# A change to a kernel

A Trainium2 kernel in raw Bass. Each change is traced through the code before it is run; then its result is given, and at the end why.

## The inputs

From the reference program:

~~~python
D_MODEL = 1024
BATCH = 1
SEQ = 512
DEPTH = 1
HEAD_DIM = 64
D_MIX = D_MODEL
RG_WIDTH = 3 * D_MIX // 8
HG_WIDTH = 3 * D_MIX // 8
SC_WIDTH = D_MIX - RG_WIDTH - HG_WIDTH
RG_HEADS = RG_WIDTH // HEAD_DIM
HG_HEADS = HG_WIDTH // HEAD_DIM
RG_CONV = 4
SC_CONV = 3
FFN_CONV = 3
RG_C = 8.0
HG_CHUNK = 64
D_FF = 2816
PLE_DIM = 256
EPS = 1e-6
PROJ_SIZES = [RG_WIDTH, RG_WIDTH,
              HG_WIDTH, HG_WIDTH, HG_WIDTH, HG_WIDTH,
              SC_WIDTH, SC_WIDTH, SC_WIDTH]
N_PROJ = sum(PROJ_SIZES)
PROJ_SPLITS = [int(s) for s in np.cumsum(PROJ_SIZES)[:-1]]
CHUNK = 64
Q_BLOCK = 128
NORM_EPS = 1e-6
MLA_HEADS = 8
MLA_Q_RANK = 384
MLA_KV_RANK = 256
MLA_NOPE = 64
MLA_ROPE = 32
MLA_QK_DIM = MLA_NOPE + MLA_ROPE
MLA_V = 64
ROPE_THETA = 10000.0
FOX_HEADS = 8
FOX_HEAD_DIM = 64
FOX_WIDTH = FOX_HEADS * FOX_HEAD_DIM
SSM_HEADS = 16
SSM_HEAD_DIM = 64
SSM_INNER = SSM_HEADS * SSM_HEAD_DIM
SSM_GROUPS = 2
SSM_STATE = 128
SSM_CONV = 4
N_BRANCH = 3
def setup_inputs(seed=0):
    out = dict(first_inputs(seed))
    for name, value in second_inputs(seed + 1).items():
        if name != "x":
            out[name + "_2"] = value
    return out
def setup_inputs(seed=0):
    import zlib
    import numpy as np
    out = dict(_drawn_inputs(seed))
    spreads = {}
    factors = {'rg_b_r': 8.0,
     'rg_b_i': 8.0,
     'mix_out_gain': 3.052,
     'norm_ffn_gain': 3.954,
     'norm_mix_g_2': 3.354,
     'b_gate_2': 8.0,
     'mla_q_norm_g_2': 8.0,
     'mla_kv_norm_g_2': 8.0,
     'mla_q_gain_2': 8.0,
     'mla_k_gain_2': 8.0,
     'fox_q_gain_2': 8.0,
     'fox_k_gain_2': 8.0,
     'ssm_conv_b_2': 22.966,
     'ssm_D_2': 200.0,
     'ssm_norm_g_2': 18.958,
     'norm_ffn_g_2': 12.221,
     'ffn_conv_b_2': 23.913}
    for name, (base, spread) in spreads.items():
        noise = np.random.default_rng([zlib.crc32(name.encode()), seed]).standard_normal(out[name].shape)
        drawn = base * np.exp(spread * noise) if base else spread * noise
        out[name] = __import__('jax').numpy.asarray(drawn.astype(out[name].dtype))
    for name, factor in factors.items():
        out[name] = (out[name] * factor).astype(out[name].dtype)
    return out
~~~

## The kernel

This version passes the check below. Parts that the changes do not touch are left out, as marked.

~~~python
from contextlib import ExitStack
import numpy as np
import concourse.bass as bass
from concourse import mybir
F32 = mybir.dt.float32
F32R = mybir.dt.float32r
I32 = mybir.dt.int32
ACT = mybir.ActivationFunctionType
ALU = mybir.AluOpType
AX = mybir.AxisListType.X
P = 128
S = 512
NT = S // P
D = 1024
KD = D // P
# ... lines 16 to 18 left out
HD = 64
RG, HG, SC = 3, 3, 2
A_U, A_GATE, B_Q, B_F, B_V, B_G, C_B, C_C, C_V = 0, 3, 6, 9, 12, 15, 18, 20, 22
N_PROJ = 24
EARLY = (0, 1, 2, 6, 7)
PLE = 256
MLA_Q, MLA_KV, ROPE = 384, 256, 32
NOPE, QK = 64, 96
# ... lines 27 to 59 left out
    for tile, name, rows, first in PARAM_ROWS:
# ... lines 61 to 64 left out
def pc(name, first=0):
    return PCOL[name, first]
# ... lines 67 to 81 left out
TILE0, CHUNK0, N_TILES = stage_bases()
# ... lines 83 to 86 left out
LEVELS = 7
def counted(names):
    return {n: i + 1 for i, n in enumerate(names.split())}
SMALL_W = 80
# ... lines 91 to 97 stand in the diff
TWO_PI_PARTS = [6.28125, 0.0019340515136718750, 1.255665914e-06]
PI_BELOW = 3.1415925
ROUNDING = 12582912.0
def inv_freq():
    inv = (1.0 / (np.float32(10000.0) ** (np.arange(0, ROPE, 2, dtype=np.float32) / np.float32(ROPE)))).astype(np.float32)
    return np.ascontiguousarray(np.concatenate([inv, inv])[:, None])
LOG_EXP = "natural_log_exp_and_others"
# ... lines 105 to 111 stand in the diff
STREAMED = ("ffn1", "final", "ffn2")
SQ_BASE = {name: sum(n for m, n in NORMS[:i] if m not in STREAMED) for i, (name, _) in enumerate(NORMS)}
NORM_BASE = {name: sum(n for _, n in NORMS[:i]) for i, (name, _) in enumerate(NORMS)}
X_IN, X_WOUT1, X_DOWN1, X_PLE, X_WOUT2, X_DOWN2 = 0, 8, 16, 24, 32, 40
RG_DVE = counted("u b2 recurrence gated")
RG_ACT = counted("r_sigmoid sigmoids exps beta gelus")
RG_PE = counted("r_gate i_gate")
# ... lines 119 to 121 left out
def build(nc, dram, out):
    ctx = ExitStack()
    with ctx:
        def sem(name):
            return ctx.enter_context(nc.semaphore(name))
# ... lines 127 to 130 left out
            t = nc.alloc_sbuf_tensor_at(name, shape, dt, offset=place["at"])
# ... lines 132 to 135 left out
        WHI = fixed("WHI", [P, 2, WT], F32R)
        WLO = fixed("WLO", [P, 2, WT], F32R)
# ... lines 138 to 140 left out
        ONES = fixed("ONES", [P, P])
# ... lines 142 to 144 left out
        CAUSAL = fixed("CAUSAL", [P, P])
# ... lines 146 to 148 left out
        PRM = fixed("PRM", [P, 5 * P])
        EPSC = fixed("EPSC", [P, 1])
# ... lines 151 to 161 left out
        def at(name, kb, shape, dt=F32):
            return nc.alloc_sbuf_tensor_at(name, shape, dt, offset=arena + int(kb * 1024))
# ... lines 164 to 166 left out
        Z = at("Z", 0, [P, N_PROJ, S])
# ... lines 168 to 220 left out
        YFHI = at("YFHI", 0, [P, 4, S], F32R)
        YFLO = at("YFLO", 8, [P, 4, S], F32R)
        YMHI = at("YMHI", 32, [P, 4, S], F32R)
        YMLO = at("YMLO", 40, [P, 4, S], F32R)
# ... lines 225 to 251 stand in the diff
        RS2 = nc.alloc_sbuf_tensor_at("RS2", [P, 2, S], F32, offset=r_at)
        YS2HI = at("YS2HI", 48, [P, KD, S], F32R)
        YS2LO = at("YS2LO", 64, [P, KD, S], F32R)
        MGHI = at("MGHI", 80, [P, KD, S], F32R)
# ... lines 256 to 260 left out
        fsum_d = nc.dram_tensor("fsum_d", (2, 8, S), F32).ap()
        yshi_d = nc.dram_tensor("yshi_d", (P, KD, S), F32R).ap()
        yslo_d = nc.dram_tensor("yslo_d", (P, KD, S), F32R).ap()
        x_acc, s_signs = sem("x_acc"), sem("s_signs")
        ss_dve, ss_act, ss_pe = sem("ss_dve"), sem("ss_act"), sem("ss_pe")
        s_rows, s_dec, s_spill, s_pos = sem("s_rows"), sem("s_dec"), sem("s_spill"), sem("s_pos")
        s_abc = [sem("s_abc0"), sem("s_abc1")]
# ... lines 268 to 273 stand in the diff
        mp_act, mp_dve, mp_pe = sem("mp_act"), sem("mp_dve"), sem("mp_pe")
        mh_p, mh_sq, mh_free, mh_ms, mh_r, mh_qk, mh_v, mh_va = (sem(f"mh_{x}") for x in "p sq free ms r qk v va".split())
        g_sig, g_mid, g_sum, g_hi, g_lo = (sem(f"g_{x}") for x in "sig mid sum hi lo".split())
        s_oa = sem("s_oa")
        s_reload, s_fcols = sem("s_reload"), sem("s_fcols")
        PS = ctx.enter_context(nc.psum_tensor("PS", [P, 8, S], F32))
        s_raw = [sem("s_raw0"), sem("s_raw1")]
        s_hi, s_lo, s_started = sem("s_hi"), sem("s_lo"), sem("s_started")
        s_chunk, s_bank_free = sem("s_chunk"), sem("s_bank_free")
        n_sq, n_ms, n_r, n_h, n_hi, n_lo = (sem(f"n_{x}") for x in "sq ms r h hi lo".split())
        s_x, n_sum = sem("s_x"), sem("n_sum")
        s_const, s_mask, s_zeroed, s_params, s_pt, s_ptc, s_setup_a, s_setup_v = (
            sem(x) for x in "s_const s_mask s_zeroed s_params s_pt s_ptc s_setup_a s_setup_v".split())
        s_xin, s_xt, s_small = sem("s_xin"), sem("s_xt"), sem("s_small")
        rg_dve, rg_act, rg_pe = sem("rg_dve"), sem("rg_act"), sem("rg_pe")
        sc_done = sem("sc_done")
        hg_act, hg_dve, hg_pe = sem("hg_act"), sem("hg_dve"), sem("hg_pe")
        hn_sq, hn_ps, hn_l, hn_r, hn_g, hn_y, hn_hi, hn_lo = (sem(f"hn_{x}") for x in "sq ps l r g y hi lo".split())
        f_acc, f_tap, f_silu, f_prod, f_hi, f_lo = (sem(f"f_{x}") for x in "acc tap silu prod hi lo".split())
        e_hi, e_lo, e_p, e_pt, e_phi, e_plo, e_pp, e_g = (
            sem(f"e_{x}") for x in "hi lo p pt phi plo pp g".split())
        s_ot, s_oc, s_out = sem("s_ot"), sem("s_oc"), sem("s_out")
        def f32(t):
            return t.bitcast(F32)
        def wtile(tensor, slot, kts, cols, offset=0):
# ... lines 299 to 303 left out
        def _(sp):
            def load(t, slot, kts, cols, src):
                if not isinstance(t, int) or t >= 2:
                    sp.wait_ge(s_lo, t - 1)
                half = kts // 2
# ... lines 309 to 386 left out
            with sp.Fori(0, 2) as i:
                for j in range(2):
                    t, slot = i * 2 + (t0 + j), (t0 + j) % 2
# ... lines 390 to 397 left out
            with sp.Fori(1, 3) as i:
                for pair in range(2):
                    col = sp.snap(i * 512 + (pair * 256 - 512))
                    for j, b in ((0, 0), (1, 1), (2, None), (3, 2), (4, None)):
                        n = t0 + 5 * pair + j
                        t, slot = i * 10 + (n - 10), n % 2
# ... lines 404 to 421 left out
        def _(pool):
# ... lines 423 to 451 left out
            def sum_squares(name, first):
                pool.wait_ge(n_h, NORM_BASE[name])
# ... lines 454 to 466 left out
            pool.dma_start(POSI[NOPE:QK, :], dram["positions_2"].broadcast_to([ROPE, S])).then_inc(s_pos, 16)
# ... lines 468 to 471 left out
            pool.dma_start(fsum_d[0], CUM[32:40, :]).then_inc(s_rows, 16)
            pool.dma_start(fsum_d[1], SMT[32:40, 4, :]).then_inc(s_rows, 16)
# ... lines 474 to 477 left out
            with pool.Fori(0, HEADS // 2) as i:
                for b in range(2):
                    pool.wait_ge(h_dfree, i * 2 + (b + 1))
                    pool.dma_start(ABC[:, b, :], acum_d[bass.ds(i * 2 + b, 1), :].broadcast_to([P, S])).then_inc(s_abc[b], 16)
# ... lines 482 to 509 stand in the diff
            pool.wait_ge(s_spill, 32)
            pool.dma_start(YS2HI[:], yshi_d).then_inc(s_reload, 16)
            pool.dma_start(YS2LO[:], yslo_d).then_inc(s_reload, 16)
            sum_squares("ffn2", X_WOUT2)
        @block.scalar
        def _(act):
            def hi_at(t):
                act.wait_ge(s_raw[t % 2], PER_LOAD * (t // 2 + 1))
                if t:
                    act.wait_ge(s_started, t)
                act.activation(WHI[:, t % 2, :], WRAW[:, t % 2, :], ACT.Copy).then_inc(s_hi, 1)
            def hi_in_loop(i, per, t):
                act.wait_ge(s_raw[t % 2], i * (per // 2 * PER_LOAD) + PER_LOAD * (t // 2 + 1))
                act.wait_ge(s_started, i * per + t)
                act.activation(WHI[:, t % 2, :], WRAW[:, t % 2, :], ACT.Copy).then_inc(s_hi, 1)
            def norm(name, src, ready, scratch, width, to=None):
                use, first, n = NORM_USE[name], NORM_BASE[name], NORM_N[name]
                if first:
                    act.wait_ge(n_h, first)
                    act.wait_ge(n_lo, LO_BEFORE[name])
                act.preload_act_table_set(LOG_EXP)
                for c in range(0 if name in STREAMED else n):
                    act.wait_ge(*ready(c))
                    act.activation(scratch[:, c, :], src(c), ACT.Square).then_inc(n_sq, 1)
                act.wait_ge(n_ms, use + 1)
                act.activation(LNT[:], PS[:, 4, :], ACT.Ln, bias=EPSC[:, 0:1], scale=1.0 / width)
                act.drain()
                act.activation(R[:], LNT[:], ACT.Exp, scale=-0.5).then_inc(n_r, 1)
                if to is not None:
                    for c in range(n):
                        act.wait_ge(n_h, first + c + 1)
                        act.activation(to[:, c, :], scratch[:, c, :], ACT.Copy).then_inc(n_hi, 1)
# ... lines 542 to 556 left out
            def ffn(n):
                t0, c0, tap, first = TILE0[f"up{n}"], CHUNK0[f"up{n}"], FFN_TAP[n][2], (n - 1) * NF
                act.preload_act_table_set(SILU)
                bias = pc("ffn_conv_b_2")
                with act.Fori(0, NF // 2) as i:
                    def newest(c, acc, chunk):
                        act.wait_ge(s_chunk, i * 4 + (c0 + c + 1))
                        act.activation(acc, PS[:, (c0 + c) % 4, :], ACT.Identity,
                                       bias=PRM[:, bass.ds(chunk + bias, 1)] if n == 2 else 0.0,
                                       scale=PRM[:, bass.ds(chunk + tap, 1)]).then_inc(f_acc, 1)
# ... lines 567 to 575 left out
                    for m in range(2):
                        act.wait_ge(f_prod, i * 2 + (first + m + 1))
                        act.activation(FHI[:, bass.ds(i * 2 + m, 1), :], FU[:, m:m + 1, :], ACT.Copy).then_inc(f_hi, 1)
# ... lines 579 to 590 left out
            act.activation(SOFT[:, 0, :], SOFT[:, 0, :], ACT.Exp, scale=-1.0).then_inc(s_setup_a, 1)
            act.wait_ge(n_lo, KD)
            evacuate("proj1", Z, part=(0, 2))
            evacuate("proj1", Z, part=(2, 3))
            act.wait_ge(s_setup_v, 1)
            act.activation(LOWB[:, 0, :], LOWB[:, 1, :], ACT.Exp).then_inc(s_setup_a, 1)
            act.wait_ge(rg_pe, RG_PE["r_gate"])
            for c in range(RG):
# ... lines 599 to 604 stand in the diff
                last = act.activation(IG[:, c, :], PS[:, 4 + c, :], ACT.Sigmoid,
                                      bias=PRM[:, pc("rg_b_i") + c:pc("rg_b_i") + c + 1])
            last.then_inc(rg_act, 1)
            act.drain()
            for c in range(RG):
                act.activation(TH[:, c, :], RR[:, c, :], ACT.Tanh, scale=CNEG[:, 0, c:c + 1])
                act.activation(AD[:, c, :], RR[:, c, :], ACT.Exp, scale=CNEG[:, 0, c:c + 1])
                last = act.activation(Z[:, A_U + c, :], RR[:, c, :], ACT.Exp, scale=CNEG[:, 1, c:c + 1])
            last.then_inc(rg_act, 1)
            evacuate("proj1", Z, part=(4, 5))
            act.wait_ge(rg_dve, RG_DVE["b2"])
# ... lines 616 to 622 stand in the diff
            act.preload_act_table_set(LOG_EXP)
            act.wait_ge(sc_done, 1)
            act.wait_ge(rg_dve, RG_DVE["gated"])
            for k, c in enumerate(EARLY):
                act.activation(Z[:, C_B + k, :], YP[:, c, :], ACT.Square).then_inc(hn_sq, 1)
            act.wait_ge(hn_ps, 1)
            act.activation(Z[:, C_B:C_B + 4, :], PS[:, 4:8, :], ACT.Ln, bias=EPSC[:, 0:1], scale=1.0 / HD)
            act.activation(Z[:, C_B + 4, :], PS[:, 0, :], ACT.Ln, bias=EPSC[:, 0:1], scale=1.0 / HD).then_inc(hn_l, 1)
            act.drain()
            act.activation(Z[:, C_B:C_B + 5, :], Z[:, C_B:C_B + 5, :], ACT.Exp, scale=-0.5).then_inc(hn_r, 1)
            with act.Fori(0, HG) as i:
# ... lines 634 to 637 left out
                act.activation(HVS[:], Z[:, bass.ds(i + B_V, 1), :], ACT.Copy).then_inc(hg_act, 1)
                dve("qk")
                act.activation(HG_[:], HG_[:], ACT.Ln).then_inc(hg_act, 1)
                for b in range(LEVELS):
                    dve(f"d{b}")
                    act.activation(HDD[:, b % 2, :], HDD[:, b % 2, :], ACT.Exp).then_inc(hg_act, 1)
# ... lines 644 to 646 left out
                act.activation(HEGL[:], HG_[:, P - 1:S:P], ACT.Exp).then_inc(hg_act, 1)
# ... lines 648 to 652 left out
                act.activation(YP[:, bass.ds(i + RG, 1), :], PS[:, 3:4, :], ACT.Copy).then_inc(hg_act, 1)
            act.drain()
            for c in range(RG, RG + HG):
                act.activation(SQ1[:, c, :], YP[:, c, :], ACT.Square).then_inc(hn_sq, 1)
            def hi_of(order):
                for k in order:
                    c = (EARLY + (3, 4, 5))[k]
                    act.wait_ge(hn_y, k + 1)
                    act.activation(HHI[:, c, :], YP[:, c, :], ACT.Copy).then_inc(hn_hi, 1)
# ... lines 662 to 665 left out
            act.activation(SQ1[:, RG:RG + HG, :], SQ1[:, RG:RG + HG, :], ACT.Exp, scale=-0.5).then_inc(hn_r, 1)
# ... lines 667 to 670 left out
            for c in range(KD):
                act.wait_ge(s_x, X_DOWN1 + c + 1)
                act.activation(HHI[:, c, :], X[:, c, :], ACT.Copy).then_inc(e_hi, 1)
            act.wait_ge(e_pt, 1)
            act.activation(PHI[:], PS[:, 6:8, :], ACT.Copy).then_inc(e_phi, 1)
            t0, c0 = TILE0["pleproj"], CHUNK0["pleproj"]
            hi_at(t0 + 1)
            for c in range(KD):
                act.wait_ge(s_chunk, c0 + c + 1)
                act.activation(PP[:, c, :], PS[:, (c0 + c) % 4, :], ACT.Copy).then_inc(s_bank_free, 1)
            act.drain().then_inc(e_pp, 1)
            t0, c0 = TILE0["plegate"], CHUNK0["plegate"]
            for c in range(KD):
                if c % 2 == 0:
                    hi_at(t0 + c // 2 + 1)
                act.wait_ge(s_chunk, c0 + c + 1)
                if c >= 2:
                    act.wait_ge(s_x, X_PLE + c - 1)
                act.activation(PG[:, c % 2, :], PS[:, (c0 + c) % 4, :], ACT.Sigmoid).then_inc(s_bank_free, 1)
                act.drain().then_inc(e_g, 1)
            norm("final", lambda c: X[:, c, :], lambda c: (s_x, X_PLE + c + 1), NRM, D)
            norm("mix2", lambda c: X[:, c, :], lambda c: (n_h, NORM_BASE["mix2"]), NRM, D, HHI)
            t, c = TILE0["small"], CHUNK0["small"]
# ... lines 694 to 699 stand in the diff
            act.activation(SMT[0:SMALL_W, 1, :], SMT[0:SMALL_W, 0, :], ACT.Abs)
            act.drain()
            act.activation(SMT[0:SMALL_W, 1, :], SMT[0:SMALL_W, 1, :], ACT.Exp, scale=-1.0)
            act.activation(SMB[64:80, 2:3], SMB[64:80, 2:3], ACT.Exp)
            act.drain().then_inc(ss_act, 1)
            t0, c0 = TILE0["xbc"], CHUNK0["xbc"]
            w, b = pc("ssm_conv_w_2") + 3 * NXBC, pc("ssm_conv_b_2")
            with act.Fori(0, 3) as i:
                for j in range(2):
                    hi_in_loop(i, 2, t0 + j + 1)
                    for m in range(2):
                        c = 2 * j + m
                        bank = (c0 + c) % 4
                        act.wait_ge(s_chunk, i * 4 + (c0 + c + 1))
                        act.activation(XBC[:, bass.ds(i * 4 + c, 1), :], PS[:, bank:bank + 1, :], ACT.Identity,
                                       bias=PRM[:, bass.ds(i * 4 + (b + c), 1)], scale=PRM[:, bass.ds(i * 4 + (w + c), 1)]
                                       ).then_inc(x_acc, 1)
            t0, c0 = TILE0["z"], CHUNK0["z"]
            for c in range(KD):
                if c % 2 == 0:
                    hi_at(t0 + c // 2 + 1)
                if c == 0:
                    act.wait_ge(s_bank_free, 4 + c0)
# ... lines 723 to 728 left out
                act.wait_ge(s_chunk, c0 + c + 1)
                act.activation(ZS[:, c, :], PS[:, (c0 + c) % 4, :], ACT.Silu).then_inc(s_bank_free, 1)
# ... lines 731 to 742 left out
            def attention(at):
                def out_of_bank(u):
                    nk = (u % 4 + 1) * P
                    act.wait_ge(a_t, at(u + 1))
                    if u >= 2:
                        act.wait_ge(a_pv, at(u - 1))
                    act.activation(PT[:, u % 2, 0:nk], PS[:, 4 + u % 2, 0:nk], ACT.Copy).then_inc(a_pt, 1)
                for u in range(8):
                    nk = (u % 4 + 1) * P
                    act.wait_ge(a_mx, at(u + 1))
                    if u >= 2:
                        act.wait_ge(a_t, at(u - 1))
                    act.activation(PR[:, u % 2, 0:nk], PS[:, u % 4, 0:nk], ACT.Exp, bias=NMX[:, 0, u:u + 1],
                                   accum_out=NMX[:, 1, u:u + 1]).then_inc(a_exp, 1)
                    if u:
                        out_of_bank(u - 1)
                out_of_bank(7)
                act.wait_ge(a_o, at(8))
            def heads_out(hi, first):
                for c in range(4):
                    act.wait_ge(o_t, first + c + 1)
                    act.activation(hi[:, c, :], PS[:, 4 + c, :], ACT.Copy).then_inc(o_hi, 1)
                act.wait_ge(o_lo, first + 4)
            t0, c0 = TILE0["foxqk"], CHUNK0["foxqk"]
            with act.Fori(0, 2) as i:
                def root(c):
                    act.wait_ge(q_ms, i * 4 + (c + 1))
                    act.wait_ge(q_done, i * 4 + (c + 1))
                    act.activation(RF[:, c % 2, :], PS[:, 4 + c % 2, :], ACT.Ln, bias=EPSC[:, 0:1], scale=1.0 / HD)
                    act.drain()
                    act.activation(RF[:, c % 2, :], RF[:, c % 2, :], ACT.Exp, scale=-0.5).then_inc(q_r, 1)
                for j in range(2):
                    hi_in_loop(i, 2, t0 + j + 1)
                    for m in range(2):
                        c = 2 * j + m
                        bank = (c0 + c) % 4
                        act.wait_ge(s_chunk, i * 4 + (c0 + c + 1))
                        if c >= 2:
                            act.wait_ge(q_ms, i * 4 + (c - 1))
                        act.activation(SQF[:, c % 2, :], PS[:, bank, :], ACT.Square).then_inc(q_sq, 1)
                        act.activation(QKR[:, bass.ds(i * 4 + c, 1), :], PS[:, bank:bank + 1, :], ACT.Copy
                                       ).then_inc(s_bank_free, 1)
# ... lines 785 to 793 stand in the diff
                    act.activation(VF[:, tc, half * 256:(half + 1) * 256], PS[:, c % 4, 0:256], ACT.Copy
# ... lines 795 to 821 stand in the diff
            with act.Fori(0, 2) as i:
                for j in range(2):
                    def head(k):
                        return i * 4 + (2 * j + k)
                    def root(hh):
                        act.wait_ge(mh_ms, head(hh + 3))
# ... lines 828 to 830 left out
                        act.activation(RS2[0:QK, :, :], RS2[0:QK, :, :], ACT.Exp, scale=-0.5).then_inc(mh_r, 1)
                    hi_in_loop(i, 2, t0 + j + 1)
                    for hh in range(2):
                        act.wait_ge(mh_p, head(hh + 1))
                        act.wait_ge(mh_ms, head(hh + 1))
                        act.activation(SQM[0:QK, 2 * hh, :], PS[0:QK, 2 * hh, :], ACT.Square)
                        act.activation(SQM[0:NOPE, 2 * hh + 1, :], PS[0:NOPE, 2 * hh + 1, :], ACT.Square).then_inc(mh_sq, 1)
                        act.wait_ge(mh_qk, head(hh + 1))
                        act.activation(QR[0:QK, hh, :], PS[0:QK, 2 * hh, :], ACT.Copy)
                        act.activation(KR[0:NOPE, hh, :], PS[0:NOPE, 2 * hh + 1, :], ACT.Copy).then_inc(mh_free, 1)
                    root(0)
                    act.wait_ge(mh_v, i * 2 + (j + 1))
                    act.activation(VA[:, :, bass.ds(i * 2 * P + j * P, P)], PS[:, 7, :].rearrange("p (q n) -> p q n", n=P),
                                   ACT.Copy).then_inc(mh_va, 1)
# ... lines 845 to 850 left out
            with act.Fori(0, 2) as i:
                for pair in range(2):
                    t, c, chunk = t0 + 5 * pair, c0 + 12 * pair, 2 * pair
                    act.wait_ge(g_lo, i * 4 + (chunk + 1))
                    def sigmoids(branch, to, first):
                        for m in range(2):
                            n = c + first + m
                            act.wait_ge(s_chunk, i * 24 + (n + 1))
                            act.activation(to[:, m, :], PS[:, n % 4, :], ACT.Sigmoid,
                                           bias=PRM[:, bass.ds(i * 4 + (gate + branch * KD + chunk + m), 1)]
# ... lines 861 to 882 left out
        def _(dve):
            def lo(t, slot):
                dve.wait_ge(s_hi, t + 1)
                dve.tensor_tensor(WLO[:, slot, :], WRAW[:, slot, :], f32(WHI[:, slot, :]), ALU.subtract
                                  ).then_inc(s_lo, 1)
            def add_lo(to, a, hi_part):
                return dve.tensor_tensor(to, a, f32(hi_part), ALU.subtract)
            def stt(out, in0, scalar, in1, op0=ALU.mult, op1=ALU.mult):
                return dve.scalar_tensor_tensor(out=out, in0=in0, scalar=scalar, in1=in1, op0=op0, op1=op1)
            def norm(name, src, gain, scratch, hi_to=None, lo_to=None, out=None):
                use, n = NORM_USE[name], NORM_N[name]
                dve.wait_ge(n_r, use + 1)
                def low(c):
                    dve.wait_ge(n_hi, LO_BEFORE[name] + c + 1)
                    add_lo(lo_to[:, c, :], scratch[:, c, :], hi_to[:, c, :]).then_inc(n_lo, 1)
                for c in range(n):
                    to = scratch[:, c, :] if out is None else out(c)
                    stt(to, src(c), PRM[:, gain + c:gain + c + 1], R[:]).then_inc(n_h, 1)
                    if lo_to is not None and c:
                        low(c - 1)
                if lo_to is not None:
                    low(n - 1)
# ... lines 905 to 1013 left out
            low = PRM[:, pc("hg_lower_bounds"):pc("hg_lower_bounds") + HG]
# ... lines 1015 to 1246 left out
                    def at(b):
                        return i * 2 + (8 * g + b + 1)
# ... lines 1249 to 1291 left out
            def attend(mask, at, col):
                for u in range(8):
                    scores(mask, u, at)
                    if u >= 3:
                        output(u - 3, at, col)
                for u in (5, 6, 7):
                    output(u, at, col)
            def heads_out(hi, lo_to, first):
                for c in range(4):
                    dve.wait_ge(o_hi, first + c + 1)
                    add_lo(lo_to[:, c, :], PS[:, 4 + c, :], hi[:, c, :]).then_inc(o_lo, 1)
            dve.tensor_scalar(QKG[:, 0:1], QKG[:, 0:1], HD ** -0.5, None, ALU.mult)
            dve.tensor_scalar(QKG[:, 2:3], QKG[:, 2:3], QK ** -0.5, None, ALU.mult)
            dve.drain().then_inc(q_done, 2)
            t0, c0 = TILE0["foxqk"], CHUNK0["foxqk"]
            with dve.Fori(0, 2) as i:
                def scaled(c):
                    qk = QKR[:, bass.ds(i * 4 + c, 1), :]
                    dve.wait_ge(q_r, i * 4 + (c + 1))
                    stt(qk, qk, QKG[:, bass.ds(i, 1)], RF[:, c % 2:c % 2 + 1, :])
                    dve.drain().then_inc(q_done, 1)
                for j in range(2):
                    lo(i * 2 + (t0 + j + 1), (t0 + j + 1) % 2)
                    for c in ((0,) if j == 0 else (1, 2)):
# ... lines 1316 to 1332 stand in the diff
                dve.tensor_scalar(SW[rope, n, half:ROPE], IDENT[rope, NOPE:NOPE + half], QKG[rope, 2 + n:3 + n], None, ALU.mult)
            dve.drain().then_inc(mp_dve, 1)
            ang, cos, n, t = (ANG[rope, k, :] for k in range(4))
            dve.wait_ge(s_pos, 16)
            dve.tensor_copy(ang, POSI[rope, :])
# ... lines 1338 to 1346 left out
            for part in TWO_PI_PARTS:
                stt(ang, n, -part, ang, op1=ALU.add)
                dve.drain()
            dve.tensor_scalar(t, ang, np.pi / 2, -TWO_PI, ALU.is_gt, ALU.mult)
            dve.drain()
            stt(cos, t, np.pi / 2, ang, ALU.add, ALU.add)
            dve.drain()
# ... lines 1354 to 1359 stand in the diff
            dve.wait_ge(mp_pe, MP_PE["kswap"])
            stt(KROT[rope, :], KROT[rope, :], QKG[rope, 3:4], cos)
            dve.tensor_tensor(MR[rope, :], PS[rope, 6, :], SIN[rope, :], ALU.mult)
# ... lines 1363 to 1368 stand in the diff
                for j in range(2):
                    lo(i * 2 + (t0 + j + 1), (t0 + j + 1) % 2)
                    for hh in range(2):
                        n = i * 4 + (2 * j + hh)
                        to_q, to_k = (lambda rows_, t=t: t[rows_, bass.ds(n, 1), :] for t in (QA, KA))
# ... lines 1374 to 1388 left out
            with dve.Fori(0, 2) as i:
                for pair in range(2):
                    t, c, chunk = t0 + 5 * pair, c0 + 12 * pair, 2 * pair
                    def gated(gate, to, first):
                        for m in range(2):
                            n = c + first + m
                            dve.wait_ge(g_sig, i * 12 + (6 * pair + gate + m + 1))
                            dve.wait_ge(s_chunk, i * 24 + (n + 1))
                            dve.tensor_tensor(to[:, m, :], to[:, m, :], PS[:, n % 4, :], ALU.mult).then_inc(s_bank_free, 1)
# ... lines 1398 to 1419 left out
        def _(pe):
            def mm(out, lhsT, rhs, start=True, stop=True):
                return pe.matmul(out, lhsT, rhs, start=start, stop=stop)
# ... lines 1423 to 1432 left out
            def weights(slot, kts, cols, m, offset=0, width=P):
                hi, lo = (wtile(t, slot, kts, cols, offset) for t in (WHI, WLO))
# ... lines 1435 to 1464 left out
            def norm(name, scratch):
                use, first, n = NORM_USE[name], SQ_BASE[name], NORM_N[name]
                if use:
                    pe.wait_ge(n_r, use)
                if name in STREAMED:
                    pe.wait_ge(n_sum, STREAMED.index(name) + 1)
                    last = mm(PS[:, 4, :], ONES[:], R[:])
                else:
                    for c in range(n):
                        pe.wait_ge(n_sq, first + c + 1)
                        last = mm(PS[:, 4, :], ONES[:], scratch[:, c, :], start=c == 0, stop=c == n - 1)
                last.then_inc(n_ms, 1)
# ... lines 1477 to 1586 left out
            for g in range(2):
# ... lines 1588 to 1606 left out
                with pe.Fori(0, 4) as i:
                    for b in range(2):
                        pe.wait_ge(h_m, i * 2 + (8 * g + b + 1))
                        for q in range(NT):
                            head = bass.ds(i * P + b * HD, HD)
                            last = mm(PS[:, q, head], DM[:, b, q * P:(q + 1) * P], XD[:, q, head])
                        last.then_inc(h_y, 1)
                pe.wait_ge(ss_dve, SS_DVE[f"ysum{g}"])
                for q in range(NT):
                    for j in range(4):
# ... lines 1617 to 1623 stand in the diff
                        pe.wait_ge(a_exp, at(u - 3))
                    mm(PS[:, u % 4, 0:(qb + 1) * P], QS[0:k_rows, slot + hh, qb * P:(qb + 1) * P],
                       KS[0:k_rows, slot + hh, 0:(qb + 1) * P]).then_inc(a_s, 1)
                def weighted(u):
                    pe.wait_ge(a_pt, at(u + 1))
                    if u >= 2:
                        pe.wait_ge(a_o, at(u - 1))
                    for kb in range(u % 4 + 1):
                        last = mm(PS[:, 6 + u % 2, 0:HD], PT[:, u % 2, kb * P:(kb + 1) * P], values(kb, u // 4),
                                  start=kb == 0, stop=kb == u % 4)
                    last.then_inc(a_pv, 1)
                for u in range(4):
                    score(u)
                for u in range(8):
                    pe.wait_ge(a_exp, at(u + 1))
                    if u >= 2:
                        pe.wait_ge(a_pt, at(u - 1))
                    for kb in range(u % 4 + 1):
                        last = pe.transpose(PS[:, 4 + u % 2, kb * P:(kb + 1) * P], PR[:, u % 2, kb * P:(kb + 1) * P], IDENT[:])
                    last.then_inc(a_t, 1)
                    if u < 4:
                        score(u + 4)
                    if u:
                        weighted(u - 1)
                weighted(7)
                pe.wait_ge(a_o, at(8))
            def heads_out():
                for c in range(4):
                    for q in range(NT):
                        last = pe.transpose(PS[:, 4 + c, q * P:(q + 1) * P], OH[:, q, c * P:(c + 1) * P], IDENT[:])
                    last.then_inc(o_t, 1)
            t0, c0 = TILE0["foxqk"], CHUNK0["foxqk"]
            with pe.Fori(0, 2) as i:
                def sums(c):
                    pe.wait_ge(q_sq, i * 4 + (c + 1))
                    if c >= 2:
                        pe.wait_ge(q_r, i * 4 + (c - 1))
                    mm(PS[:, 4 + c % 2, :], BONES[:], SQF[:, c % 2, :]).then_inc(q_ms, 1)
                for j in range(2):
                    pe.wait_ge(s_lo, i * 2 + (t0 + j + 1))
                    for m in range(2):
                        c = 2 * j + m
                        pe.wait_ge(s_bank_free, i * 4 + (c0 + c + 1))
                        exact(PS[:, (c0 + c) % 4, :], *weights((t0 + j) % 2, KD, 256, m * P), *moving(HHI, HLO), KD,
                              opening=m == 0).then_inc(s_chunk, 1)
# ... lines 1669 to 1672 left out
            for half in range(2):
                t = t0 + half
                pe.wait_ge(s_lo, t + 1)
                w_hi, w_lo = weights(t % 2, KD, 256, 0, width=256)
                for tc in range(NT):
                    c, cols = c0 + 4 * half + tc, slice(tc * P, (tc + 1) * P)
# ... lines 1679 to 1695 stand in the diff
                    pe.wait_ge(s_lo, t + 1)
# ... lines 1697 to 1712 stand in the diff
                for j in range(2):
                    slot = (t0 + j) % 2
                    def head(k):
                        return i * 4 + (2 * j + k)
                    def sums(hh):
# ... lines 1718 to 1723 left out
                        mm(PS[rope, 6, :], SW[rope, 0, :], QR[rope, hh, :]).then_inc(mh_ms, 1)
# ... lines 1725 to 1735 left out
                    for tc in range(NT):
                        cols = slice(tc * P, (tc + 1) * P)
                        last = exact(PS[:, 7, cols].rearrange("p (h n) -> p h n", n=HD), lambda k: CQHI[:, 3 + k, cols],
                                     lambda k: CQLO[:, 3 + k, cols], lambda k: v_hi[:, k], lambda k: v_lo[:, k], 2)
                    last.then_inc(mh_v, 1)
                    sums(1)
            pe.wait_ge(mh_va, 5)
            pe.wait_ge(mh_r, 9)
            pe.wait_ge(mh_qk, 10)
# ... lines 1745 to 1751 stand in the diff
            pe.wait_ge(o_lo, 8)
            with pe.Fori(0, 2) as i:
                for pair in range(2):
                    t, c = t0 + 5 * pair, c0 + 12 * pair
                    plan = ((0, 0, KD, 0, (HHI, HLO)), (1, 2, KD, 0, (HHI, HLO)), (2, 4, 4, 0, (YMHI, YMLO)),
                            (2, 6, 4, 1024, (YFHI, YFLO)), (3, 8, KD, 0, (HHI, HLO)), (4, 10, KD, 0, (YS2HI, YS2LO)))
                    for j, first, kts, offset, rhs in plan:
# ... lines 1759 to 1762 left out
                        for m in range(2):
                            n = c + first + m
                            pe.wait_ge(s_bank_free, i * 24 + (n + 1))
                            exact(PS[:, n % 4, :], *weights((t + j) % 2, kts, 256, m * P, offset=offset), *moving(*rhs), kts,
                                  opening=m == 0 and offset == 0).then_inc(s_chunk, 1)
# ... lines 1768 to 1791 left out
~~~

## The check

Each version is built for the chip and then run in the instruction-level simulator with its race detector on. The run must end, and the outputs must be finite and agree with the reference within bounds. A version can fail by a data race, a semaphore race, a deadlock, NaN or inf, wrong values, a read of memory that it has not written, or a refusal by the build. The simulator fills memory that was never written with NaN and refuses most reads of bytes that still belong to an earlier tile.

## Change 1, to the kernel above

~~~diff
--- before.py
+++ after.py
@@ -91,7 +91,7 @@
 SS_DVE = counted("v dl packed tok xdw0 h0 yt0 ysum0 y0 xdw1 h1 yt1 ysum1 y1")
 SS_ACT = counted("raw e silu pexp dec bt0 bt1")
 SS_PE = counted("tok turned0 states0 yoff0 yturned0 turned1 states1 yoff1 yturned1")
-MP_ACT = counted("squares trig")
+MP_ACT = counted("trig")
 MP_DVE = counted("swaps angles krot")
 MP_PE = counted("kswap")
 TWO_PI = 2 * np.pi
@@ -105,7 +105,7 @@
 SILU = "silu_and_others"
 SIGMOID = "sigmoid_and_others"
 SMALL_LOADS = 16 * 16
-NORMS = [("mix1", 8), ("ffn1", 8), ("final", 8), ("mix2", 8), ("ssm", 8), ("mlaq", 3), ("mlakv", 2), ("ffn2", 8)]
+NORMS = [("mix1", 8), ("ffn1", 8), ("final", 8), ("mix2", 8), ("ssm", 8), ("ffn2", 8)]
 NORM_USE = {name: i for i, (name, _) in enumerate(NORMS)}
 NORM_N = dict(NORMS)
 LO_BEFORE = {name: sum(n for m, n in NORMS[:i] if m != "final") for i, (name, _) in enumerate(NORMS)}
@@ -225,27 +225,30 @@
         PR = at("PR", 16, [P, 2, S])
         PT = at("PT", 20, [P, 2, S])
         OH = at("OH", 24, [P, NT, S])
-        QS = at("QS", 76, [P, 4, S])
-        KS = at("KS", 84, [P, 4, S])
         NMX = at("NMX", 98.5, [P, 3, 8])
         QKR = at("QKR", 32, [P, 8, S])
         VF = at("VF", 48, [P, NT, S])
         SQF = at("SQF", 56, [P, 2, S])
         RF = at("RF", 60, [P, 2, S])
-        CQHI = at("CQHI", 16, [P, 5, S], F32R)
-        CQLO = at("CQLO", 26, [P, 5, S], F32R)
-        CR = at("CR", 36, [P, 5, S])
-        ANG = at("ANG", 56, [P, 4, S])
-        NC = at("NC", 84, [P, 3, S])
-        QA = at("QA", 36, [P, 8, S])
-        KA = at("KA", 52, [P, 8, S])
-        VA = at("VA", 68, [P, NT, S])
-        SQM = at("SQM", 76, [P, 4, S])
-        QR = at("QR", 84, [P, 2, S])
-        KR = at("KR", 88, [P, 2, S])
+        FQS = at("FQS", 56, [P, 4, S])
+        FKS = at("FKS", 64, [P, 4, S])
+        CR = at("CR", 16, [P, 5, S])
+        NC = at("NC", 26, [P, 3, S])
+        CQHI = at("CQHI", 72, [P, 5, S], F32R)
+        CQLO = at("CQLO", 82, [P, 5, S], F32R)
+        ANG = at("ANG", 84, [P, 4, S])
+        QA = at("QA", 32, [P, 8, S])
+        KA = at("KA", 48, [P, 8, S])
+        VA = at("VA", 64, [P, NT, S])
+        SQM = at("SQM", 16, [P, 4, S])
+        QR = at("QR", 24, [P, 2, S])
+        KR = at("KR", 28, [P, 2, S])
+        MQS = at("MQS", 72, [P, 4, S])
+        MKS = at("MKS", 80, [P, 4, S])
         CG = at("CG", 92, [P, S])
         POSI = at("POSI", 94, [P, S], I32)
         SIN = at("SIN", 94, [P, S])
+        KSQ = SIN[0:ROPE, :]
         KROT = at("KROT", 96, [P, S])
         SW = at("SW", 98, [P, 2, ROPE])
         MR = nc.alloc_sbuf_tensor_at("MR", [P, S], F32, offset=reset_at)
@@ -268,6 +271,7 @@
         h_dfree, h_d, h_e, h_m, h_y = (sem(f"h_{x}") for x in "dfree d e m y".split())
         a_s, a_mx, a_exp, a_t, a_pt, a_pv, a_o = (sem(f"a_{x}") for x in "s mx exp t pt pv o".split())
         a_ready = sem("a_ready")
+        c_sq, c_ms, c_r, c_h, c_hi, c_lo = (sem(f"c_{x}") for x in "sq ms r h hi lo".split())
         s_frow = [sem("s_frow0"), sem("s_frow1")]
         q_sq, q_ms, q_r, q_done, v_out = (sem(x) for x in "q_sq q_ms q_r q_done v_out".split())
         o_t, o_hi, o_lo = sem("o_t"), sem("o_hi"), sem("o_lo")
@@ -482,28 +486,28 @@
             pool.wait_ge(n_lo, LO_BEFORE["ssm"] + KD)
             pool.dma_start(yshi_d, YSHI[:]).then_inc(s_spill, 16)
             pool.dma_start(yslo_d, YSLO[:]).then_inc(s_spill, 16)
-            pool.memset(QS[64:96, :, :], 1.0)
-            pool.memset(KS[64:96, :, :], 1.0)
+            pool.wait_ge(q_done, 10)
+            pool.memset(FQS[64:96, :, :], 1.0)
+            pool.memset(FKS[64:96, :, :], 1.0)
             pool.drain()
             with pool.Fori(0, 2) as i:
                 for j in range(2):
                     slots = slice(2 * j, 2 * j + 2)
                     pool.wait_ge(a_s, i * 16 + (8 * j + 8))
-                    pool.wait_ge(q_done, i * 2 + (j + 7))
-                    pool.dma_start(QS[65:66, slots, :], fsum_d[0:1, bass.ds(i * 4 + 2 * j, 2), :]).then_inc(s_frow[j], 16)
-                    pool.dma_start(KS[64:65, slots, :], fsum_d[1:2, bass.ds(i * 4 + 2 * j, 2), :]).then_inc(s_frow[j], 16)
+                    pool.dma_start(FQS[65:66, slots, :], fsum_d[0:1, bass.ds(i * 4 + 2 * j, 2), :]).then_inc(s_frow[j], 16)
+                    pool.dma_start(FKS[64:65, slots, :], fsum_d[1:2, bass.ds(i * 4 + 2 * j, 2), :]).then_inc(s_frow[j], 16)
                     for hh in range(2):
                         b = slice(hh * HD, (hh + 1) * HD)
-                        for to, first in ((QS, j), (KS, 4 + j)):
+                        for to, first in ((FQS, j), (FKS, 4 + j)):
                             pool.tensor_copy(to[0:HD, 2 * j + hh:2 * j + hh + 1, :], QKR[b, bass.ds(i * 2 + first, 1), :])
                     pool.drain().then_inc(a_ready, 1)
             pool.wait_ge(mh_qk, 10)
-            pool.wait_ge(mh_ms, 10)
+            pool.wait_ge(mh_v, 4)
             with pool.Fori(0, 2) as i:
                 for j in range(2):
                     pool.wait_ge(a_s, i * 16 + (8 * j + 40))
                     for hh in range(2):
-                        for to, of in ((QS, QA), (KS, KA)):
+                        for to, of in ((MQS, QA), (MKS, KA)):
                             pool.tensor_copy(to[0:QK, 2 * j + hh:2 * j + hh + 1, :], of[0:QK, bass.ds(i * 4 + (2 * j + hh), 1), :])
                     pool.drain().then_inc(a_ready, 1)
             pool.wait_ge(a_o, 64)
@@ -599,6 +603,8 @@
                 last = act.activation(RR[:, c, :], PS[:, 4 + c, :], ACT.Sigmoid,
                                       bias=PRM[:, pc("rg_b_r") + c:pc("rg_b_r") + c + 1])
             last.then_inc(rg_act, 1)
+            act.drain()
+            act.activation(Z[:, B_F:B_F + HG, :], Z[:, B_F:B_F + HG, :], ACT.Sigmoid)
             evacuate("proj1", Z, part=(3, 4))
             act.wait_ge(rg_pe, RG_PE["i_gate"])
             for c in range(RG):
@@ -616,7 +622,6 @@
             act.activation(TH[:], TH[:], ACT.Sqrt, scale=-1.0).then_inc(rg_act, 1)
             act.activation(Z[:, A_GATE:A_GATE + RG, :], Z[:, A_GATE:A_GATE + RG, :], ACT.Gelu_apprx_tanh
                            ).then_inc(rg_act, 1)
-            act.activation(Z[:, B_F:B_F + HG, :], Z[:, B_F:B_F + HG, :], ACT.Sigmoid)
             act.activation(Z[:, B_Q:B_Q + HG, :], Z[:, B_Q:B_Q + HG, :], ACT.Silu)
             act.activation(Z[:, B_G:B_G + HG, :], Z[:, B_G:B_G + HG, :], ACT.Silu).then_inc(hn_g, 1)
             evacuate("proj1", Z, part=(5, 6))
@@ -694,6 +699,7 @@
             hi_at(t + 1)
             act.wait_ge(s_chunk, c + 1)
             act.activation(SMC[0:SMALL_W, :], PS[0:SMALL_W, c % 4, :], ACT.Copy)
+            act.activation(KSQ, PS[0:ROPE, c % 4, :], ACT.Square)
             act.activation(KROT[NOPE:QK, :], PS[0:ROPE, c % 4, :], ACT.Copy).then_inc(s_bank_free, 1)
             act.drain().then_inc(ss_act, 1)
             act.wait_ge(ss_dve, SS_DVE["v"])
@@ -785,9 +791,16 @@
                         if c:
                             root(c - 1)
                 root(3)
+            hi_at(TILE0["foxv"] + 1)
+            act.wait_ge(mp_dve, MP_DVE["angles"])
+            act.activation(SIN[NOPE:QK, :], ANG[NOPE:QK, 0, :], ACT.Sin)
+            act.activation(ANG[NOPE:QK, 1, :], ANG[NOPE:QK, 1, :], ACT.Sin)
+            act.drain().then_inc(mp_act, 1)
+            act.preload_act_table_set(LOG_EXP)
             t0, c0 = TILE0["foxv"], CHUNK0["foxv"]
             for half in range(2):
-                hi_at(t0 + half + 1)
+                if half:
+                    hi_at(t0 + 2)
                 for tc in range(NT):
                     c = c0 + 4 * half + tc
                     act.wait_ge(s_chunk, c + 1)
@@ -795,27 +808,30 @@
                                    ).then_inc(s_bank_free, 1)
             act.drain().then_inc(v_out, 1)
             act.wait_ge(s_spill, 32)
-            with act.Fori(0, 4) as i:
-                attention(lambda k: i * 8 + k)
-            heads_out(YFHI, 0)
             t0, c0 = TILE0["mlac"], CHUNK0["mlac"]
             for c in range(5):
                 if c % 2 == 0:
                     hi_at(t0 + c // 2 + 1)
                 act.wait_ge(s_chunk, c0 + c + 1)
+                if c >= 3:
+                    act.wait_ge(c_ms, c - 2)
+                act.activation(NC[:, c % 3, :], PS[:, (c0 + c) % 4, :], ACT.Square).then_inc(c_sq, 1)
                 act.activation(CR[:, c, :], PS[:, (c0 + c) % 4, :], ACT.Copy).then_inc(s_bank_free, 1)
+            act.wait_ge(c_ms, 5)
+            act.wait_ge(n_h, NORM_BASE["ffn2"])
+            act.activation(RS2[:, 0, :], PS[:, 4, :], ACT.Ln, bias=EPSC[:, 0:1], scale=1.0 / MLA_Q)
+            act.activation(RS2[:, 1, :], PS[:, 5, :], ACT.Ln, bias=EPSC[:, 0:1], scale=1.0 / MLA_KV)
             act.drain()
-            norm("mlaq", lambda c: CR[:, c, :], lambda c: (s_chunk, c0 + 5), NC, MLA_Q, CQHI)
-            norm("mlakv", lambda c: CR[:, 3 + c, :], lambda c: (s_chunk, c0 + 5), NC, MLA_KV, CQHI[:, 3:5, :])
-            act.wait_ge(n_lo, LO_BEFORE["ffn2"])
+            act.activation(RS2[:], RS2[:], ACT.Exp, scale=-0.5).then_inc(c_r, 1)
+            for c in range(5):
+                act.wait_ge(c_h, c + 1)
+                act.activation(CQHI[:, c, :], CR[:, c, :], ACT.Copy).then_inc(c_hi, 1)
+            act.wait_ge(c_lo, 5)
+            with act.Fori(0, 4) as i:
+                attention(lambda k: i * 8 + k)
+            heads_out(YFHI, 0)
             for hh in range(2):
-                act.activation(SQM[NOPE:QK, 2 * hh + 1, :], KROT[NOPE:QK, :], ACT.Square)
-            act.drain().then_inc(mp_act, 1)
-            act.wait_ge(mp_dve, MP_DVE["angles"])
-            act.activation(SIN[NOPE:QK, :], ANG[NOPE:QK, 0, :], ACT.Sin)
-            act.activation(ANG[NOPE:QK, 1, :], ANG[NOPE:QK, 1, :], ACT.Sin)
-            act.drain().then_inc(mp_act, 1)
-            act.preload_act_table_set(LOG_EXP)
+                act.activation(SQM[NOPE:QK, 2 * hh + 1, :], KSQ, ACT.Copy)
             for credit, n in ((mh_free, 2), (mh_va, 1), (mh_r, 1)):
                 act.drain().then_inc(credit, n)
             t0 = TILE0["mlahead"]
@@ -1316,17 +1332,7 @@
                         scaled(c)
                 scaled(3)
             t0 = TILE0["foxv"]
-            for t in (t0 + 1, t0 + 2):
-                lo(t, t % 2)
-            dve.wait_ge(s_spill, 32)
-            with dve.Fori(0, 4) as i:
-                attend(CAUSAL, lambda k: i * 8 + k, lambda hh: i * P + hh * HD)
-            heads_out(YFHI, YFLO, 0)
-            t0 = TILE0["mlac"]
-            for t in (t0 + 1, t0 + 2, t0 + 3):
-                lo(t, t % 2)
-            norm("mlaq", lambda c: CR[:, c, :], pc("mla_q_norm_g_2"), NC, CQHI, CQLO)
-            norm("mlakv", lambda c: CR[:, 3 + c, :], pc("mla_kv_norm_g_2"), NC, CQHI[:, 3:5, :], CQLO[:, 3:5, :])
+            lo(t0 + 1, (t0 + 1) % 2)
             half, rope = ROPE // 2, slice(NOPE, QK)
             for n in range(2):
                 dve.tensor_scalar(SW[rope, n, 0:half], IDENT[rope, NOPE + half:QK], -1.0, QKG[rope, 2 + n:3 + n], ALU.mult, ALU.mult)
@@ -1354,6 +1360,7 @@
             for v in (ang, cos):
                 dve.tensor_scalar(v, v, PI_BELOW, -PI_BELOW, ALU.min, ALU.max)
             dve.drain().then_inc(mp_dve, 1)
+            lo(t0 + 2, (t0 + 2) % 2)
             dve.tensor_scalar(CG[0:NOPE, :], ONES[0:NOPE, 0:1].broadcast_to([NOPE, S]), QKG[0:NOPE, 2:3], None, ALU.mult)
             dve.wait_ge(mp_act, MP_ACT["trig"])
             dve.tensor_scalar(CG[rope, :], cos, QKG[rope, 2:3], None, ALU.mult)
@@ -1363,6 +1370,22 @@
             dve.drain()
             dve.tensor_tensor(KROT[rope, :], KROT[rope, :], MR[rope, :], ALU.add)
             dve.drain().then_inc(mp_dve, 1)
+            t0 = TILE0["mlac"]
+            for t in (t0 + 1, t0 + 2, t0 + 3):
+                lo(t, t % 2)
+            dve.wait_ge(c_r, 1)
+            def low(c):
+                dve.wait_ge(c_hi, c + 1)
+                add_lo(CQLO[:, c, :], CR[:, c, :], CQHI[:, c, :]).then_inc(c_lo, 1)
+            for c in range(5):
+                g = pc("mla_q_norm_g_2") + c if c < 3 else pc("mla_kv_norm_g_2") + c - 3
+                stt(CR[:, c, :], CR[:, c, :], PRM[:, g:g + 1], RS2[:, c // 3, :]).then_inc(c_h, 1)
+                if c:
+                    low(c - 1)
+            low(4)
+            with dve.Fori(0, 4) as i:
+                attend(CAUSAL, lambda k: i * 8 + k, lambda hh: i * P + hh * HD)
+            heads_out(YFHI, YFLO, 0)
             dve.drain().then_inc(mh_qk, 2)
             t0 = TILE0["mlahead"]
             with dve.Fori(0, 2) as i:
@@ -1617,7 +1640,7 @@
                         last = pe.transpose(PS[:, 4 + j, q * P:(q + 1) * P], YT[:, q, j * P:(j + 1) * P], IDENT[:])
                 last.then_inc(ss_pe, 1)
             norm("ssm", NS)
-            def attention(k_rows, slot, at, values):
+            def attention(QS, KS, k_rows, slot, at, values):
                 def score(u):
                     hh, qb = u // 4, u % 4
                     if u >= 4:
@@ -1679,17 +1702,13 @@
                     pe.wait_ge(s_bank_free, c + 1)
                     exact(PS[:, c % 4, 0:256], lambda k: HHI[:, k, cols], lambda k: HLO[:, k, cols], w_hi, w_lo, KD,
                           opening=tc == 0).then_inc(s_chunk, 1)
-            pe.wait_ge(s_bank_free, 4 + CHUNK0["mlac"])
-            pe.wait_ge(v_out, 1)
-            pe.drain().then_inc(a_s, 16)
-            with pe.Fori(0, 2) as i:
-                for j in range(2):
-                    pe.wait_ge(a_ready, i * 2 + (j + 1))
-                    pe.wait_ge(s_frow[j], i * 32 + 32)
-                    attention(HD + 2, 2 * j, lambda k: i * 16 + (8 * j + k),
-                              lambda kb, hh: VF[:, kb, bass.ds(i * 2 * P + j * P + hh * HD, HD)])
-            heads_out()
+            pe.wait_ge(mp_dve, MP_DVE["swaps"])
+            mm(PS[NOPE:QK, 6, :], SW[NOPE:QK, 1, :], KROT[NOPE:QK, :]).then_inc(mp_pe, 1)
+            pe.wait_ge(q_r, 8)
             t0, c0 = TILE0["mlac"], CHUNK0["mlac"]
+            def latent_sums(c):
+                pe.wait_ge(c_sq, c + 1)
+                mm(PS[:, 4 + c // 3, :], ONES[:], NC[:, c % 3, :], start=c in (0, 3), stop=c in (2, 4)).then_inc(c_ms, 1)
             for c in range(5):
                 t, cols = t0 + c // 2, 256 if c < 4 else 128
                 if c % 2 == 0:
@@ -1697,16 +1716,24 @@
                 pe.wait_ge(s_bank_free, c0 + c + 1)
                 exact(PS[:, (c0 + c) % 4, :], *weights(t % 2, KD, cols, (c % 2) * P), *moving(HHI, HLO), KD,
                       opening=c % 2 == 0).then_inc(s_chunk, 1)
+                if c:
+                    latent_sums(c - 1)
+            latent_sums(4)
+            pe.wait_ge(s_bank_free, 4 + CHUNK0["merge"])
+            pe.wait_ge(v_out, 1)
+            pe.wait_ge(c_r, 1)
+            pe.wait_ge(mp_dve, MP_DVE["krot"])
+            pe.drain().then_inc(a_s, 16)
+            with pe.Fori(0, 2) as i:
+                for j in range(2):
+                    pe.wait_ge(a_ready, i * 2 + (j + 1))
+                    pe.wait_ge(s_frow[j], i * 32 + 32)
+                    attention(FQS, FKS, HD + 2, 2 * j, lambda k: i * 16 + (8 * j + k),
+                              lambda kb, hh: VF[:, kb, bass.ds(i * 2 * P + j * P + hh * HD, HD)])
+            heads_out()
+            rope = slice(NOPE, QK)
             pe.wait_ge(o_lo, 4)
-            norm("mlaq", NC)
-            norm("mlakv", NC)
-            rope = slice(NOPE, QK)
-            pe.wait_ge(mp_dve, MP_DVE["swaps"])
-            mm(PS[rope, 6, :], SW[rope, 1, :], KROT[rope, :]).then_inc(mp_pe, 1)
-            pe.wait_ge(mp_dve, MP_DVE["krot"])
-            pe.wait_ge(mp_act, MP_ACT["trig"])
-            pe.wait_ge(n_lo, LO_BEFORE["ffn2"])
-            pe.wait_ge(s_bank_free, 4 + CHUNK0["merge"])
+            pe.wait_ge(c_lo, 5)
             pe.drain().then_inc(mh_ms, 2)
             t0 = TILE0["mlahead"]
             with pe.Fori(0, 2) as i:
@@ -1745,7 +1772,7 @@
             with pe.Fori(0, 2) as i:
                 for j in range(2):
                     pe.wait_ge(a_ready, i * 2 + (j + 5))
-                    attention(QK, 2 * j, lambda k: i * 16 + (8 * j + k + 32),
+                    attention(MQS, MKS, QK, 2 * j, lambda k: i * 16 + (8 * j + k + 32),
                               lambda kb, hh: VA[:, kb, bass.ds(i * 2 * P + j * P + hh * HD, HD)])
             heads_out()
             t0, c0 = TILE0["merge"], CHUNK0["merge"]
~~~

### Trace

1. Hunks in order.
- MP_ACT becomes `counted("trig")`.
- NORMS loses mlaq and mlakv, moving bases.
- The arena map changes: FQS 56–64, FKS 64–72, CR 16–26, NC 26–32, CQHI 72–82, CQLO 82–92, ANG 84–92, QA 32–48, KA 48–64, VA 64–72, SQM 16–24, QR/KR 24–32, MQS/MKS 72–88, KSQ = SIN rows 0–31.
- Six `c_` semaphores are added.
- Pool gates memsets on `q_done` 10 and the MLA copies on `mh_v` 4.
- ACT: the B_F sigmoid moves earlier, KSQ is squared at "small", Sin moves before foxv, and latent normalisation comes before Fox attention.
- DVE: rope work and latent scaling move before attention; its `s_spill` wait goes.
- PE: kswap goes after foxv, latent sums go into banks 4 and 5, and attention takes QS and KS as arguments.

2. Counts. NORM_BASE["ffn2"] is 5*8 = 40 and LO_BEFORE["ffn2"] is 32. ffn2's use index is 5, so its consumers wait for `n_ms` and `n_r` 6, the sixth norm on each. mlaq and mlakv increments left all the `n_` semaphores together. `mp_act` now gets one increment and DVE waits for 1. The three lists agree.

3. The B_F sigmoid. Is Z[9:12] evacuated? Parts (0,2), (2,3) … (5,6) share 24 chunks, four per trip if even, so parts up to 3 cover 0–11. The body of `evacuate` is left out. The new `act.drain()` separates earlier ACT writes from the in-place read. The next readers still follow `hn_g` or later ACT increments, issued later on a strict FIFO. No PSUM bank is added.

4. KSQ. It is written from `PS[0:ROPE, c % 4, :]` before the Copy that carries `s_bank_free`, so the bank is still held. POSI, SIN[NOPE:QK] and KSQ share bytes 94–96 KiB but on partitions 64–95 against 0–31. Could an SSM buffer use rows 0–31 there meanwhile? Those allocations are left out; POSI already lives through that span in rows 64–95, so only a buffer of at most 64 rows could intrude. The printed lines show none. Values match: KROT was the same unrotated PSUM rows.

5. Foxv start, for a cycle. ACT runs `hi_at(t0+1)`, needing PE to have opened foxv tile t0, whose low part came from the foxqk loop. ACT then waits for "angles" = 2. DVE needs only `lo(t0+1)`, satisfied by that hi, then `s_pos`, and reaches 2. PE's half 0 has four banks already free. ACT then does Sin, evacuates half 0, and PE opens half 1, meeting `s_started` t0+2. ACT's `hi_at(t0+2)` feeds DVE's `lo(t0+2)`. DVE's kswap wait is met by PE after half 1, since swaps is already 1. No cycle.

6. Rope data. SIN overwrites POSI only after "angles", which follows DVE's POSI copy. DVE reads cos after `mp_act` 1. KROT is read by PE before `mp_pe`, and rewritten by DVE after it. Bank 6 holds kswap; its reader is the MR multiply, ended before "krot", and PE waits for krot before attention writes bank 6.

7. mlac trips. c=0: PE opens tile t0, whose low part is foxv's `lo(t0+2)`; ACT squares into NC slot 0 and copies CR. c=1: PE does chunk 1, then `latent_sums(0)` on `c_sq` 1. c=2: ACT's hi for t0+2 waits until PE opens t0+1, whose low DVE has done after krot. c=3: ACT waits `c_ms` 1 before rewriting slot 0; PE met that after chunk 1. c=4: the bank of chunk 0 is free, `latent_sums(2)` needs `c_sq` 3 already given, and PE opens t0+2. Then sums 3 and 4 end with `c_ms` 5. Everything advances.

8. Latent banks and values. Sums 0–2 accumulate in bank 4 and 3–4 in bank 5, with start at 0 and 3, so each group alone holds its bank, as the Trainium skill's PSUM page asks. Foxqk's Ln reads of banks 4 and 5 end before `q_r` 8, which PE waits for. The RS2 Ln reads end before `c_r`, which PE waits for before transposes. ACT waits `n_h` 40 before overwriting R, so the ssm norm's reads are over. DVE uses `RS2[:, c // 3, :]` and the right gain columns; `low(c-1)` waits for `c_hi`, which itself follows `c_h`, so its same-engine read of CR is fenced.

9. Removed `s_spill` on DVE. Bytes 0–32 may hold the spilled YS tensors. ACT still waits 32 before NC and CR. DVE's first writes there, CR and then OH, follow `c_r`; YFLO follows `o_hi`. The order carries over. For Pool's FKS at 64–72, could the unfinished spill live there? The former memset at 76–92, and QKR, VF, SQF and RF at 32–64, ran before any spill wait; each 16 KiB tensor fits neither those nor the 64–76 gap, leaving 0–32.

10. Fox attention. `q_done` reaches 2+8 = 10, after the last SQF and RF use, so the memset over 56–64 is safe. The rows 65 of FQS and 64 of FKS are loaded after `pool.drain()`, and PE waits `s_frow`. PE's `a_s` credit of 16 opens both pairs; i=1 waits 24 and 32. Pool depends on nothing PE holds behind it. PR and PT over CR start only after ACT's `c_lo` 5; OH over NC follows `c_ms` and `c_r`. Scores start after `s_bank_free` 4+CHUNK0["merge"], covering mlac's last evacuation.

11. MLA heads. SQM at 16–24 replaces PR and PT; ACT writes it after `heads_out`, by which time PE has transposed and earlier PT reads are done. QR and KR replace OH after `o_t`. QA and KA replace QKR, VF and FQS; DVE's last `output` follows `a_pv` of the last pair. VA replaces FKS after the same. PE waits `o_lo` 4 and `c_lo` 5, covering banks 4–7 and CQ data. RS2 reuse follows ACT's five `c_h` waits.

12. Second attention. MQS/MKS lie over CQHI/CQLO. Is `mh_v` 4 enough? It is attached to the last v product of the fourth pair, and matmuls complete in program order on the skill's TensorE page; only `sums(1)` follows, reading SQM, QR and SW, outside 72–88. `mh_qk` 10 shows QA and KA complete. `a_s` is 48 after Fox, so waits of 40 and 48 pass; 56 and 64 follow scores of MLA pairs 0 and 1. OH and PR overwrite QR and SQM only after PE's later `a_s`. YS2LO at 64–80 reloads after `a_o` 64.

13. Names. DVE's new `low` replaces a tensor name last needed in the HG section, and `g` and `t` are rebound after use. PE's `rope` is set before its loop. The partition starts 0 and 64 are quadrant starts.

14. Weighing. No wait lacks its increment and no printed overlap is unordered. The riskiest access is Pool's write of MQS/MKS over CQHI/CQLO, closed by `pool.wait_ge(mh_v, 4)`. The residue is KSQ's long life among unprinted SSM buffers, and early use of MR and SW bytes. The forecast is a pass.

Verdict before the run: it passes the check (chance of passing: 80 in 100).

### Result

The version passed the check.

## Why change 1 passed

A near version failed with a data race:

~~~text
RaceCondition: Single-core race (core 0)
READ(Z_76) without proper synchronization with prior op WRITE(Z_76) which is Activation instruction #36, but this READ is only synchronized with Activation instructions through #34.
Prior Instruction I-1392 : ACT Activation wait:S[s_chunk]>=10 out=[dt.float32@Z_76_set+4608:[[12288, 128], [1, 512]]] in=[dt.float32@PS_set+512:[[4096, 128], [1, 512]], 0, 1, 0] func=ActivationFunctionType.Copy  update:S[s_bank_free]++1
Current Instruction I-1408 : ACT Activation out=[dt.float32@Z_76_set+4608:[[12288, 128], [1, 1536]]] in=[dt.float32@Z_76_set+4608:[[12288, 128], [1, 1536]], 0, 1, 0] func=ActivationFunctionType.Sigmoid 
~~~

From that version to this one:

~~~diff
--- before.py
+++ after.py
@@ -604,4 +604,5 @@
                                       bias=PRM[:, pc("rg_b_r") + c:pc("rg_b_r") + c + 1])
             last.then_inc(rg_act, 1)
+            act.drain()
             act.activation(Z[:, B_F:B_F + HG, :], Z[:, B_F:B_F + HG, :], ACT.Sigmoid)
             evacuate("proj1", Z, part=(3, 4))
@@ -791,4 +792,5 @@
                             root(c - 1)
                 root(3)
+            hi_at(TILE0["foxv"] + 1)
             act.wait_ge(mp_dve, MP_DVE["angles"])
             act.activation(SIN[NOPE:QK, :], ANG[NOPE:QK, 0, :], ACT.Sin)
@@ -798,5 +800,6 @@
             t0, c0 = TILE0["foxv"], CHUNK0["foxv"]
             for half in range(2):
-                hi_at(t0 + half + 1)
+                if half:
+                    hi_at(t0 + 2)
                 for tc in range(NT):
                     c = c0 + 4 * half + tc
~~~

The easiest place to break is the moved in-place Sigmoid over `Z[:, B_F:B_F + HG, :]`. Parts (0,2) and (2,3) of `evacuate("proj1", Z, ...)` filled Z on the same engine shortly before, and the waits that stand between, on `s_setup_v` and `rg_pe`, do not cover the last of those copies. The added `act.drain()` keeps it right.

The near version lacks that line. Its message names the pair: I-1392 copies a PSUM bank to Z at element 4608, which is 9 × 512, chunk B_F. I-1408 reads 1536 elements from 4608, synchronised only through Activation #34 while the write is #36. The deciding rule comes from the message: issue order on ACT does not order a read after a write. The Trainium skill's VectorE page reports stale same-engine reads, mainly for DVE. The kernel before the change ran this Sigmoid later, beyond `act.wait_ge(rg_dve, RG_DVE["b2"])` and the Tanh/Exp block's `act.drain()`.

The other differing lines remove a cycle that was not run, since the race stopped the near version first. There ACT waited for "angles" before `hi_at(t0 + half + 1)`, while DVE's `lo(t0 + 1, ...)`, placed before the angle work, waits for that hi. Issuing `hi_at(TILE0["foxv"] + 1)` ahead of the wait breaks it.

The trace in hindsight. Step 3 decided it by naming the drain between the evacuation and the in-place read; step 5 walked hi, lo and "angles" in the order that avoids the cycle. Step 3's four chunks per trip is a guess that the message supports, since chunk 9 was written by an earlier ACT copy. Steps 4 and 9 rested on left-out allocations, step 13 on the left-out HG section. The pass settles, for the simulator, the doubts over KSQ's bytes and early MR and SW use; it shows nothing about a chip.

To carry over. When an in-place ScalarE operation is moved nearer to the ScalarE copies that fill its operand, check that a drain, or a semaphore wait that covers those copies, still lies between. When a wait on another engine's result is moved ahead of a weight-tile split, check that this engine does not first need that split.
